# Hybrid layer: chunked RWKV recurrence, differential attention and MLP

A Trainium2 kernel in Tile, and a series of changes to it. Each change is traced through the code, then its result is given.

The input is normalised, transposed and split into F32R high and low parts; projections on TensorE accumulate in PSUM, first for differential attention and then for the recurrence. The recurrence runs in four groups of two head pairs over `NC` = 9 chunks of `C` = 64 tokens. `prepare` and `products` build `eC`, `AR`, `GR` and `KB`, `inverse` builds `TT`, `chain` carries the state from chunk to chunk in the `suv` tiles and writes `Yg`, and `finish` normalises, gates and stores to `or_d`. The output projections and the MLP follow. Engines are ordered by the reads and writes of each tile, and tiles of one tag rotate through a fixed number of slots, for example two for `tt`.

## The inputs

The reference program's inputs, by name, type and shape:

~~~text
x: float32 [1, 512, 1024]
meta_tokens: float32 [16, 1024]
norm_mix_w: float32 [1, 1024]
w_in: float32 [1, 1024, 8480]
rwkv_mu: float32 [1, 3360]
rwkv_w0: float32 [1, 1024]
rwkv_w2: float32 [1, 64, 1024]
rwkv_a0: float32 [1, 1024]
rwkv_a2: float32 [1, 64, 1024]
rwkv_g2: float32 [1, 160, 1024]
rwkv_k_k: float32 [1, 1024]
rwkv_k_a: float32 [1, 1024]
rwkv_r_k: float32 [1, 16, 64]
rwkv_ln_w: float32 [1, 1024]
rwkv_ln_b: float32 [1, 1024]
rwkv_w_o: float32 [1, 1024, 1024]
diff_lq1: float32 [1, 64]
diff_lk1: float32 [1, 64]
diff_lq2: float32 [1, 64]
diff_lk2: float32 [1, 64]
diff_subln_w: float32 [1, 128]
diff_w_o: float32 [1, 1024, 1024]
w_out: float32 [1, 1024, 1024]
norm_mlp_w: float32 [1, 1024]
mlp_w1: float32 [1, 1024, 4096]
mlp_w2: float32 [1, 4096, 1024]
final_norm_w: float32 [1024]
~~~

## The kernel

This version passes the check below. Parts that the changes do not touch are left out, as marked.

~~~python
import math
from contextlib import ExitStack
import numpy as np
import concourse.bass as bass
import concourse.tile as tile
from concourse import mybir
from concourse._compat import with_exitstack
F32 = mybir.dt.float32
F32R = mybir.dt.float32r
BF16 = mybir.dt.bfloat16
AF = mybir.ActivationFunctionType
ALU = mybir.AluOpType
AX = mybir.AxisListType
PSUM = bass.MemoryType.PSUM
DRAM = bass.MemoryType.DRAM
P = 128
D = 1024
NT = D // P
S = 512
M = 16
T = S + M
TH = T // 2
PT = 576
PH = PT // 2
OFF = PT - T
NC = 9
C = 64
DFF = 4 * D
C_W = 3072
C_Q = 3360
C_G = 6432
EXPC = math.exp(-0.5)
LAM0 = 0.8 - 0.6 * math.exp(-0.3 * 0)
NORM_EPS = 1e-5
ROOT = 32.0
GN_EPS = 64e-5
R_NM, R_MU, R_W0, R_A0, R_KK, R_KA, R_RK, R_LW, R_LB, R_NF, R_SUB = 0, 8, 35, 43, 51, 59, 67, 75, 83, 91, 99
NROW = 100
K_ID, K_MSK, K_BLK, K_RST, K_CAU, K_COS, K_SIN = 0, 128, 193, 321, 385, 513, 513 + 528
KN = K_SIN + 528
# ... lines 41 to 55 left out
FILL_BEFORE = (48, 128, 208, 288)
FILL_INV, FILL_X, FILL_U, FILL_S = 3, 2, 1, 2
N_GATES = 384
@with_exitstack
def hybrid_layer(ctx: ExitStack, tc: tile.TileContext, ins, out):
    nc = tc.nc
    const = ctx.enter_context(tc.tile_pool(name="const", bufs=1))
    wpool = ctx.enter_context(tc.tile_pool(name="wpool", bufs=2))
    dram = ctx.enter_context(tc.tile_pool(name="dram", bufs=1, space=DRAM))
    wtiles = {}
    def load_raw(w, k0, nk, c0, ncol, pool, tag, bufs):
        t = pool.tile([P, nk * ncol], F32, tag=tag, name=tag, bufs=bufs)
        v = t.rearrange("p (k c) -> p k c", k=nk)
        nc.sync.dma_start(out=v, in_=w[k0 * P:(k0 + nk) * P, c0:c0 + ncol].rearrange("(k p) c -> p k c", p=P))
        return v
    def weights(w, k0, nk, c0, ncol, how=None, lo_eng=None):
        pool, tag, per, nraw, nsp = how or wtiles["how"]
        out = []
        for k in range(0, nk, per):
            hi, lo = split(load_raw(w, k0 + k, per, c0, ncol, pool, tag + "raw", nraw), pool, tag, lo_eng, nsp)
            out += [(hi[:, i, :], lo[:, i, :]) for i in range(per)]
        return out
    def split(src, pool, tag, lo_eng=None, bufs=2):
        n = math.prod(src.shape[1:])
        hi, lo = (pool.tile([P, n], F32R, tag=tag + x, name=tag + x, bufs=bufs) for x in ("hi", "lo"))
        if len(src.shape) == 3:
            hi, lo = (x.rearrange("p (a b) -> p a b", b=src.shape[-1]) for x in (hi, lo))
        split_to(src, hi, lo, lo_eng)
        return hi, lo
    def split_to(src, hi, lo, lo_eng=None):
        nc.scalar.activation(out=hi, in_=src, func=AF.Copy)
        (lo_eng or nc.vector).tensor_tensor(out=lo, in0=src, in1=hi.bitcast(F32), op=ALU.subtract)
    def mm(o, l, r, start, stop):
        return nc.tensor.matmul(o, lhsT=l, rhs=r, start=start, stop=stop)
    def mm3(outs, l_hi, l_lo, r_hi, r_lo, start, stop):
        for ps, cs in outs:
            mm(ps, l_hi, r_hi[:, cs], start, False)
        for ps, cs in outs:
            mm(ps, l_hi, r_lo[:, cs], False, False)
        for ps, cs in outs:
            mm(ps, l_lo, r_hi[:, cs], False, stop)
    p0stack = ExitStack()
    p0 = p0stack.enter_context(tc.tile_pool(name="p0", bufs=2))
    xt = []
    for i in range(4):
        t = p0.tile([P, D], F32, tag="xt", name="xt", bufs=4)
        nc.sync.dma_start(out=t, in_=ins["x"][0, P * i:P * (i + 1), :])
        xt.append(t)
    mt = p0.tile([M, D], F32, name="mt", bufs=1)
    nc.sync.dma_start(out=mt, in_=ins["meta_tokens"])
    kc = const.tile([P, K_BLK], F32, name="kc")
    nc.sync.dma_start(out=kc, in_=ins["consts"][:, 0:K_BLK])
    kt = p0.tile([P, K_CAU - K_BLK], F32, name="kt", bufs=1)
    nc.sync.dma_start(out=kt, in_=ins["consts"][:, K_BLK:K_CAU])
    ident = kc[:, K_ID:K_ID + P]
    m_str = kc[:, K_MSK:K_MSK + C]
    m_inc = kc[:, K_MSK + 1:K_MSK + 1 + C]
    blk_r = const.tile([P, P], F32R, name='blk_r')
    nc.scalar.activation(out=blk_r, in_=kt[:, 0:P], func=AF.Copy)
    blk = blk_r.bitcast(F32)
    rst = const.tile([P, PT], BF16, name='rst')
    nc.vector.tensor_copy(rst.rearrange('p (a b) -> p a b', b=C), kt[:, P:P + C].unsqueeze(1).to_broadcast((P, NC, C)))
    ldc = const.tile([P, 1], F32, name="ldc")
    nc.vector.memset(ldc, -0.5 * EXPC)
    halfs = const.tile([P, 16], F32, name="halfs")
    nc.vector.memset(halfs, -0.5)
    par = const.tile([P, NROW], F32, name="par")
    par2 = const.tile([P, R_RK], F32, name="par2")
    lam = const.tile([P, 1], F32, name="lam")
    hstack = ExitStack()
    with tc.using_default_side("right"):
        hpool = hstack.enter_context(tc.tile_pool(name="hpool", bufs=1))
    h_hi = [hpool.tile([P, T], F32R, tag=f"hh{k}", name=f"hh{k}") for k in range(NT)]
    h_lo = [hpool.tile([P, T], F32R, tag=f"hl{k}", name=f"hl{k}") for k in range(NT)]
    def inv_root(st, n):
        nc.vector.tensor_scalar(out=st, in0=st, scalar1=1.0 / D, scalar2=NORM_EPS, op0=ALU.mult, op1=ALU.add)
        nc.gpsimd.tensor_tensor(out=st, in0=st, in1=halfs[:n, 0:1], op=ALU.pow)
    psf = ctx.enter_context(tc.tile_pool(name="psf", bufs=1, space=PSUM))
    pstack = ExitStack()
    psj = pstack.enter_context(tc.tile_pool(name="psj", bufs=1, space=PSUM))
    with p0stack, tc.tile_pool(name="ps0", bufs=4, space=PSUM) as ps0:
        rows = p0.tile([P, P], F32, name="rows", bufs=1)
        nc.vector.memset(rows, 0.0)
        def row(r, n, ap):
            nc.sync.dma_start(out=rows[r:r + n, 0:ap.shape[-1]], in_=ap)
        def vec(name):
            a = ins[name]
            while len(a.shape) > 1 and name != "rwkv_r_k":
                a = a[0]
            if name == "rwkv_r_k":
                a = a[0].rearrange("h d -> (h d)")
            return a
# ... lines 148 to 155 left out
        for t, n in [(t, P) for t in xt] + [(mt, M)]:
            sq = p0.tile([P, D], F32, tag="sq", name="sq")
            rs = p0.tile([P, 1], F32, tag="rs", name="rs", bufs=5)[:n]
# ... lines 159 to 161 left out
        def turned(j):
            ps = ps0.tile([P, S], F32, tag="tp", name="tp")
            for i in range(4):
                nc.tensor.transpose(out=ps[:, P * i:P * (i + 1)], in_=xt[i][:, P * j:P * (j + 1)], identity=ident)
            return ps
        tps = [turned(j) for j in range(3)]
        pp = ps0.tile([P, P], F32, tag="tp", name="pp")
        nc.tensor.transpose(out=pp, in_=rows, identity=ident)
        nc.vector.tensor_copy(par, pp[:, 0:NROW])
        nc.vector.tensor_scalar(out=par2[:, R_MU:R_MU + 27], in0=par[:, R_MU:R_MU + 27], scalar1=-1.0, scalar2=1.0, op0=ALU.mult, op1=ALU.add)
        nc.vector.tensor_scalar(out=par2[:, R_W0:R_W0 + 16], in0=par[:, R_W0:R_W0 + 16], scalar1=0.5, scalar2=None, op0=ALU.mult)
        nc.vector.tensor_scalar(out=par2[:, R_KA:R_KA + 8], in0=par[:, R_KA:R_KA + 8], scalar1=0.5, scalar2=None, op0=ALU.mult)
        nc.vector.tensor_scalar(out=par2[:, R_KK:R_KK + 8], in0=par[:, R_KA:R_KA + 8], scalar1=-0.5, scalar2=1.0, op0=ALU.mult, op1=ALU.add)
        nc.vector.tensor_scalar(out=par2[:, 0:1], in0=par[:, R_SUB:R_SUB + 1], scalar1=LAM0 - 1.0, scalar2=None, op0=ALU.mult)
        pm = ps0.tile([P, NT, M], F32, tag="pm", name="pm", bufs=1)
        for j in range(NT):
            nc.tensor.transpose(out=pm[:, j, :], in_=mt[:, P * j:P * (j + 1)], identity=ident[0:M, 0:M])
        for j in range(NT):
            ps = tps[j] if j < 3 else turned(j)
            w = par[:, R_NM + j:R_NM + j + 1]
            for dst, src in ((slice(M, T), ps), (slice(0, M), pm[:, j, :])):
                nc.scalar.activation(out=h_hi[j][:, dst], in_=src, func=AF.Copy, scale=w)
                nc.vector.scalar_tensor_tensor(out=h_lo[j][:, dst], in0=src, scalar=w, in1=h_hi[j][:, dst].bitcast(F32), op0=ALU.mult, op1=ALU.subtract)
        lq = p0.tile([P, 4, 64], F32, name="lq", bufs=1)
        for i, name in enumerate(("diff_lq1", "diff_lk1", "diff_lq2", "diff_lk2")):
            nc.sync.dma_start(out=lq[:, i, :], in_=vec(name).partition_broadcast(P))
        lp = p0.tile([P, 2, 64], F32, name="lp", bufs=1)
        l2 = p0.tile([P, 2], F32, name="l2", bufs=1)
# ... lines 190 to 195 left out
    SMALL = (wpool, "w", 4, 2, 2)
    full = slice(0, S)
    HALVES = (slice(0, TH), slice(TH, T))
    w_in = ins["w_in"][0]
    od_d = dram.tile([P, NT, S], F32, name="od_d")
    or_d = dram.tile([P, NT, S], F32, name="or_d")
    wtiles["how"] = SMALL
    with tc.using_default_side("right"):
        gpool = hstack.enter_context(tc.tile_pool(name="gpool", bufs=1))
        early = hstack.enter_context(tc.tile_pool(name="early", bufs=1))
    th_d = dram.tile([P, 2 * NT, S], F32, name="th_d")
    with tc.tile_pool(name="pa", bufs=2) as pa, tc.tile_pool(name="psa", bufs=2, space=PSUM) as psa:
        def bank_a(tag, bufs, shape=(P, S)):
            return (psj if tag == "pj" else psa).tile(list(shape), F32, tag=tag, name=tag, bufs=bufs)
        ka = pa.tile([P, KN - K_CAU], F32, name="ka", bufs=1)
        nc.sync.dma_start(out=ka, in_=ins["consts"][:, K_CAU:KN])
        ones = pa.tile([P, 1], F32, name="ones", bufs=1)
        nc.vector.memset(ones, 1.0)
        rope = ka[:, K_COS - K_CAU:KN - K_CAU].rearrange("p (a t) -> p a t", a=2)
        cau = pa.tile([P, P], BF16, name="cau", bufs=1)
        nc.vector.tensor_copy(cau, ka[:, 0:P])
        idb = pa.tile([P, P], BF16, name="idb", bufs=1)
        nc.vector.tensor_copy(idb, ident)
        def proj_a(c0, dst):
            ws = weights(w_in, 0, NT, c0, P)
            outs = [(bank_a("pj", 2, (P, TH)), h) for h in HALVES]
            for k in range(NT):
                mm3(outs, *ws[k], h_hi[k], h_lo[k], k == 0, k == NT - 1)
            for ps, cs in outs:
                nc.scalar.activation(out=dst[:, cs], in_=ps, func=AF.Copy)
        def heads(hp):
            qk = []
            for a in range(2):
                for h in range(2):
                    c0 = C_Q + a * D + P * (2 * hp + h)
                    x = pa.tile([P, T], F32, tag="qk", name="qk", bufs=5)
# ... lines 232 to 241 left out
            xx = pa.tile([P, T], F32, tag="xx", name="xx", bufs=1)
            yy = pa.tile([P, T], F32, tag="yy", name="yy", bufs=1)
# ... lines 244 to 258 left out
            for h in range(2):
                vf = pa.tile([P, T], F32, tag="vf", name="vf", bufs=1)
                proj_a(C_Q + 2 * D + P * (2 * hp + h), vf)
                vh = pa.tile([P, 4, P], F32R, tag="vh", name="vh", bufs=4)
                vl = pa.tile([P, 4, P], F32R, tag="vl", name="vl", bufs=4)
# ... lines 264 to 275 left out
        UP, DOWN = slice(0, 64), slice(64, 128)
        def queries(x):
            out = []
            for s, (r, o) in enumerate(((UP, DOWN), (DOWN, UP))):
                t = pa.tile([P, S], F32R, tag=f"q{s}", name=f"q{s}", bufs=4)
                nc.scalar.activation(out=t[r], in_=x[r, M:T], func=AF.Copy)
                nc.gpsimd.tensor_tensor(out=t[o], in0=x[r, M:T], in1=t[r].bitcast(F32), op=ALU.subtract)
                out.append(t)
            return out
        def keys(x):
            lo = pa.tile([P, T], F32R, tag="klo", name="klo", bufs=3)
            out = []
            for s, (r, o) in enumerate(((UP, DOWN), (DOWN, UP))):
                t = pa.tile([P, T], F32R, tag=f"k{s}", name=f"k{s}", bufs=4)
                nc.scalar.activation(out=t[r], in_=x[r], func=AF.Copy)
                nc.vector.tensor_copy(t[o], t[r].bitcast(F32))
                nc.vector.tensor_tensor(out=lo[r], in0=x[r], in1=t[r].bitcast(F32), op=ALU.subtract)
                out.append(t)
            return *out, lo
        def scores(sc, q, k, i, s, c0, c1, stop):
            r = slice(64 * s, 64 * s + 64)
            qc = slice(P * i, P * (i + 1))
            mm(sc, q[s][:, qc], k[s][:, c0:c1], True, False)
            mm(sc, q[s][r, qc], k[2][r, c0:c1], False, stop)
        def softmax(q, k, i, s):
            w = M + P * (i + 1)
            cuts = ((0, w),) if w <= S else ((0, TH), (TH, T))
            p = pa.tile([P, T], F32, tag="p", name="p", bufs=6)
            mx = pa.tile([P, 2], F32, tag="mx", name="mx", bufs=4)
            rs = pa.tile([P, 2], F32, tag="rs", name="rs", bufs=4)
# ... lines 306 to 321 left out
        def attend(q, k, v, before):
            vh, vl, vm = v
            ops = bank_a("o", 1)
            r0 = pa.tile([P, 4], F32, tag="r0", name="r0", bufs=3)
            for half in range(2):
# ... lines 327 to 329 left out
                for i in (2 * half, 2 * half + 1):
                    w = M + P * (i + 1)
                    (pa0, s0), (pa1, s1) = softmax(q, k, i, 0), softmax(q, k, i, 1)
                    rc = pa.tile([P, 1], F32, tag="rc", name="rc", bufs=4)
# ... lines 334 to 341 left out
                ath = pa.tile([P, 4 * 256], F32R, tag="ath", name="ath", bufs=2)
                atl = pa.tile([P, 4 * 256], F32R, tag="atl", name="atl", bufs=2)
# ... lines 344 to 368 left out
            of = pa.tile([P, S], F32, tag="of", name="of", bufs=2)
            nc.scalar.activation(out=of, in_=ops, func=AF.Copy)
            return of, r0
        def head_scale(of, r0):
            osq = pa.tile([P, S], F32, tag="osq", name="osq", bufs=1)
# ... lines 374 to 377 left out
            rn = pa.tile([P, 4], F32, tag="rn", name="rn", bufs=2)
# ... lines 379 to 383 left out
            rb = pa.tile([P, S], F32, tag="osq", name="rb", bufs=1).rearrange("p (a b) -> p a b", a=4)
            nc.scalar.activation(out=rb, in_=rn.unsqueeze(2).to_broadcast((P, 4, P)), func=AF.Copy)
            return rb
        def head_norm(hd, of, rb):
            pn = bank_a("sm", 2)
            for i in range(4):
                nc.tensor.transpose(out=pn[:, P * i:P * (i + 1)], in_=rb[:, i, :], identity=ident)
            nc.vector.scalar_tensor_tensor(out=of, in0=pn, scalar=par2[:, 0:1], in1=of, op0=ALU.mult, op1=ALU.mult)
            nc.sync.dma_start(out=od_d[:, hd, :], in_=of)
        vms = [pa.tile([P, P], F32R, tag=f"vm{i}", name=f"vm{i}", bufs=1) for i in range(4)]
        am = pa.tile([P, 256], F32R, name="am", bufs=1)
# ... lines 395 to 404 left out
    with tc.tile_pool(name="pd", bufs=1) as pd_, tc.tile_pool(name="pe", bufs=1) as pe_, tc.tile_pool(name="pr", bufs=1) as pr_, tc.tile_pool(name="psg", bufs=2, space=PSUM) as psg, tc.tile_pool(name="psr", bufs=2, space=PSUM) as psr:
        def bank_r(tag, bufs):
            return (psg if tag == "gm" else psr).tile([P, S], F32, tag=tag, name=tag, bufs=bufs)
        def pj():
            return psj.tile([P, S], F32, tag="pj", name="pj", bufs=2)
        def sm():
            return bank_r("sm", 2)
        def py():
            return bank_r("py", 1)
        def gm():
            return bank_r("gm", 2)
        def cv(t):
            return t.rearrange("p (c t) -> p c t", t=C)
        def proj_r(c0, mc, dst, m=P):
# ... lines 419 to 427 left out
            for ps, cs in zip(pss, halves):
                n = cs.stop - cs.start
                sh = early.tile([P, TH + 1], F32, tag="sh", name="sh", bufs=2)
# ... lines 431 to 438 left out
        cen = pr_.tile([P, P], F32, name="cen")
        nc.vector.scalar_tensor_tensor(out=cen, in0=blk, scalar=-1.0 / C, in1=ident, op0=ALU.mult, op1=ALU.add)
        wa = early.tile([P, PT], F32, tag="ks", name="wa", bufs=2)
        twice = [early.tile([P, PT], F32R, name=n) for n in ("w_hi", "a_hi")]
        wa_lo = early.tile([P, PT], F32R, name="wa_lo")
# ... lines 444 to 451 left out
        g_hi, g_lo, g_end = (early.tile([P, S], F32R, name=n) for n in ("g_hi", "g_lo", "g_end"))
        for i, m in enumerate((P, 32)):
            g = early.tile([P, S], F32, tag="rsh", name="g", bufs=4)[:m]
# ... lines 455 to 463 left out
        def gates():
            for m in range(2 * NT):
                ps = psf.tile([P, S], F32, tag="fil", name="fil")
                ws = weights(w_in, 0, NT, C_G + P * m, P, (gpool, "g", 2, 2, 2), nc.gpsimd)
                cs = slice(M, T)
                for k, (whi, wlo) in enumerate(ws):
# ... lines 470 to 474 left out
                    if k == NT - 1:
                        th = gpool.tile([P, S], F32, tag="th", name="th", bufs=1)
# ... lines 477 to 481 left out
        def fill(n):
            quota[0] += n
            for _ in range(n):
                next(gate, None)
        def fill_to(n):
            fill(max(n - quota[0], 0))
        def group(grp):
            G = {"k": [], "v": [], "r": [], "n": grp}
            for name, shape in (("AR", (NC, 2, 3, C)), ("GR", (NC - 1, 2, 2, C)), ("KB", (2, 2, NC - 1, C))):
                G[name] = (pr_ if grp % 2 else pd_).tile([P] + list(shape), F32, tag=name, name=name)
            G["ND"] = pe_.tile([P, 16, 2, 32], F32, tag="ND", name="ND")
            G["N21"] = pe_.tile([P, NC, 2, 32], F32, tag="N21", name="N21", bufs=1)
            G["eC"] = pr_.tile([P, 2, NC], F32, tag="eC", name="eC", bufs=2)
            nc.gpsimd.memset(G["ND"][:, NC:16, :, :], 0.0)
            return G
        def project(grp, pr, G, which):
            ct = 2 * grp + pr
            if which == "r":
                t = dst = early.tile([P, S], F32, tag="rsh", name="rsh", bufs=4)
            else:
                t = early.tile([P, PT], F32, tag=which + "s", name=which + "s", bufs=4 if which == "v" else 2)
                nc.gpsimd.memset(t[:, 0:OFF], 0.0)
                dst = t[:, OFF:PT]
            a = "rkv".index(which)
            proj_r(a * D + P * ct, R_MU + 8 * a + ct, dst)
            G[which].append(t)
        def prepare(grp, pr, G):
# ... lines 509 to 511 left out
            def col(r, t=par):
                return t[:, r + ct:r + ct + 1]
            def temp(name):
                return pr_.tile([P, 640], F32, tag="tt", name=name, bufs=2)
            kk = pd_.tile([P, PT], F32, tag="kk", name="kk", bufs=1)
# ... lines 517 to 523 left out
            nrm = pe_.tile([P, 5, 2], F32, tag="nrm", name="nrm", bufs=2)
            nc.vector.tensor_scalar(out=nrm, in0=ps[:, 0:10].rearrange("p (a b) -> p a b", b=2), scalar1=1e-24, scalar2=None, op0=ALU.max)
            nc.gpsimd.tensor_tensor(out=nrm, in0=nrm, in1=halfs[:, 0:10].rearrange("p (a b) -> p a b", b=2), op=ALU.pow)
            def part_n():
                nrb = temp("nrb").rearrange("p (a b c) -> p a b c", a=5, b=2)
                nc.scalar.activation(out=nrb, in_=nrm.unsqueeze(3).to_broadcast((P, 5, 2, C)), func=AF.Copy, scale=-1.0)
                pk = gm()
                for b in range(4):
                    nc.tensor.transpose(out=pk[:, P * b:P * (b + 1)], in_=nrb[:, b, :, :], identity=ident)
                nc.vector.tensor_tensor(out=kk[:, 0:S], in0=pk, in1=kk[:, 0:S], op=ALU.mult)
                pk = gm()
                nc.tensor.transpose(out=pk[:, 0:C], in_=nrb[64:128, 4, :, :], identity=ident[64:128, 64:128])
                nc.vector.tensor_tensor(out=kk[:, S:PT], in0=pk[:, 0:C], in1=kk[:, S:PT], op=ALU.mult)
            raw = pr_.tile([P, 2, P], F32, tag="raw", name="raw")
# ... lines 538 to 540 left out
            w2 = pe_.tile([P, 2, P], F32R, tag="w2", name="w2")
# ... lines 542 to 545 left out
            def low_rank(a, dst, bias):
                r = slice(64 * a, 64 * a + 64)
                for i in range(2):
                    ps = gm()[:, 0:PH]
                    mm(ps, w2[:, a, :], twice[a][:, PH * i:PH * (i + 1)], True, False)
                    mm(ps, w2[r, a, :], wa_lo[r, PH * i:PH * (i + 1)], False, True)
                    nc.scalar.activation(out=dst[:, PH * i:PH * (i + 1)], in_=ps, func=AF.Tanh, scale=0.5, bias=bias)
            def part_l():
                ld = pd_.tile([P, PT], F32, tag="ld", name="ld", bufs=1)
                low_rank(0, ld, col(R_W0, par2))
                nc.scalar.activation(out=ld, in_=ld, func=AF.Identity, scale=-0.5 * EXPC, bias=ldc)
                L = temp("L")[:, 0:PT]
                nc.vector.tensor_tensor_scan(L, rst, ld, 0.0, ALU.mult, ALU.add)
                E = pd_.tile([P, NC, C + 1], F32, tag="E", name="E")
                nc.gpsimd.memset(E[:, :, 0:1], 1.0)
                nc.scalar.activation(out=E[:, :, 1:C + 1], in_=cv(L), func=AF.Exp)
                nc.scalar.activation(out=ld, in_=L, func=AF.Exp, scale=-1.0)
                nc.gpsimd.tensor_copy(G["eC"][:, pr, :], E[:, :, C])
                return ld, E
            ld, E = part_l()
            part_n()
            BK = pe_.tile([P, NC, 2, C], F32, tag="BK", name="BK", bufs=1)
            av = temp("av")[:, 0:PT]
            low_rank(1, av, col(R_A0, par2))
            t = temp("t")[:, 0:PT]
            nc.scalar.activation(out=t, in_=av, func=AF.Identity, scale=col(R_KA, par2), bias=col(R_KK, par2))
            nc.vector.tensor_tensor(out=BK[:, :, 1, :], in0=cv(t), in1=cv(ks), op=ALU.mult)
            nc.scalar.activation(out=av, in_=av, func=AF.Identity, scale=-0.5, bias=halfs[:, 0:1])
            nc.vector.tensor_tensor(out=BK[:, :, 0, :], in0=cv(av), in1=cv(kk), op=ALU.mult)
            return BK, kk, ld, E
        def masked(out, ps, m, n):
            nc.vector.tensor_tensor(out=out, in0=ps, in1=m.unsqueeze(1).to_broadcast((out.shape[0], n, m.shape[-1])), op=ALU.mult)
        def products(grp, pr, G, BK, kk, ld, E):
            ct = 2 * grp + pr
            ND, N21 = G["ND"], G["N21"]
            kkv, ei, rs = cv(kk), cv(ld), G["r"][pr]
            AR, GR, KB = G["AR"], G["GR"], G["KB"]
            for r, q in ((slice(0, 64), 0), (slice(64, 128), 2)):
                nc.vector.tensor_tensor(out=AR[r, :, pr, q, :], in0=kkv[r], in1=E[r, :, 0:C], op=ALU.mult)
            nc.vector.tensor_tensor(out=AR[:, 1:NC, pr, 1, :], in0=cv(rs), in1=E[:, 1:NC, 1:C + 1], op=ALU.mult)
            nc.vector.scalar_tensor_tensor(out=cv(rs), in0=cv(rs), scalar=par[:, R_RK + ct:R_RK + ct + 1], in1=BK[:, 1:NC, 1, :], op0=ALU.mult, op1=ALU.mult)
            nc.vector.tensor_tensor(out=BK, in0=BK, in1=ei.unsqueeze(2).to_broadcast((P, NC, 2, C)), op=ALU.mult)
            b0, b1 = slice(0, 32), slice(32, 64)
            for h in range(2):
# ... lines 590 to 592 left out
                for c0 in (1, 5):
                    cs = slice(c0, c0 + 4)
                    ps = gm().rearrange("p (c b t) -> p c b t", c=4, b=2)
                    for c in range(4):
                        mm(ps[:, c, :, :], BK[r, c0 + c, :, :], AR[r, c0 + c, pr, h:h + 2, :], True, True)
                    nc.scalar.activation(out=ND[ra, cs, pr, :], in_=ps[b0, :, h, 0:32], func=AF.Copy)
                    nc.scalar.activation(out=ND[rb, cs, pr, :], in_=ps[b1, :, h, 32:64], func=AF.Copy)
                    nc.scalar.activation(out=N21[ra, cs, pr, :], in_=ps[b0, :, h, 32:64], func=AF.Copy)
                    masked(AR[rk, cs, pr, 2 * h, :], ps[64:128, :, h, :], m_str[64:128], 4)
                    masked(GR[:, c0 - 1:c0 + 3, pr, h, :], ps[:, :, 1 - h, :], m_inc, 4)
                p0 = gm()[:, 0:C]
                mm(p0, BK[r, 0, :, :], AR[r, 0, pr, 2 * h, :], True, True)
                nc.scalar.activation(out=ND[ra, 0, pr, :], in_=p0[b0, 0:32], func=AF.Copy)
                nc.scalar.activation(out=ND[rb, 0, pr, :], in_=p0[b1, 32:64], func=AF.Copy)
                nc.scalar.activation(out=N21[ra, 0, pr, :], in_=p0[b0, 32:64], func=AF.Copy)
                nc.vector.tensor_tensor(out=AR[rk, 0, pr, 2 * h, :], in0=p0[64:128], in1=m_str[64:128], op=ALU.mult)
            for h in range(2):
                r = slice(64 * h, 64 * h + 64)
                ps = gm()
                for c in range(NC - 1):
                    nc.tensor.transpose(out=ps[:, C * c:C * (c + 1)], in_=BK[r, c, :, :], identity=ident[r, r])
                nc.scalar.activation(out=KB[:, h, pr, :, :], in_=cv(ps), func=AF.Copy)
        def inverse(G):
            n = 2 * NC
            TT = G["TT"] = pr_.tile([P, n, C], F32, tag="TT", name="TT")
            NDu = G["ND"].rearrange("p c r t -> p (c r) t")
            N2u = G["N21"].rearrange("p c r t -> p (c r) t")
            Dm, Tm = (pe_.tile([P, 32, 32], F32, tag="s4", name=x, bufs=3) for x in ("Dm", "Tm"))
            tmp = pe_.tile([P, 256], F32, tag="tmp", name="tmp")
            nc.gpsimd.memset(Tm, 0.0)
            nc.gpsimd.memset(Tm.rearrange("p a b -> p (a b)")[:, 0:1024:33], 1.0)
            nc.vector.transpose(out=Dm, in_=NDu.rearrange("p u t -> p t u"))
            for j in range(31):
                m, w = 31 - j, j + 1
                tv = tmp[:, 0:m * w].rearrange("p (a b) -> p a b", a=m)
                nc.vector.tensor_tensor(out=tv, in0=Dm[:, j + 1:32, j:j + 1].to_broadcast((P, m, w)), in1=Tm[:, j:j + 1, 0:w].to_broadcast((P, m, w)), op=ALU.mult)
                nc.vector.tensor_tensor(out=Tm[:, j + 1:32, 0:w], in0=Tm[:, j + 1:32, 0:w], in1=tv, op=ALU.add)
            T1 = pe_.tile([P, 32, 32], F32, tag="s4", name="T1", bufs=3)
            nc.vector.transpose(out=T1.rearrange("p u s -> p s u"), in_=Tm.rearrange("p t s -> p s t"))
            Td = pe_.tile([P, 32, 32], F32, tag="s4", name="Td", bufs=3)
            nc.vector.transpose(out=Td.rearrange("p u t -> p t u"), in_=Tm)
            for q in (1, 3, 0, 2):
                r = slice(32 * q, 32 * q + 32)
                o = 32 * (q % 2)
                nc.scalar.activation(out=TT[r, :, o:o + 32], in_=Td[r, 0:n, :], func=AF.Copy)
                if q % 2:
                    nc.gpsimd.memset(TT[r, :, 0:32], 0.0)
            fill_to(FILL_BEFORE[G["n"]])
            for u0 in range(0, n, 6):
                us = range(u0, u0 + 6)
                pb = pe_.tile([P, 192], F32, tag="pb", name="pb")
                ps = sm()[:, 0:192]
                for h in range(2):
                    r = slice(64 * h, 64 * h + 32)
                    r2 = slice(64 * h + 32, 64 * h + 64)
                    for u in us:
                        mm(ps[r2, 32 * (u - u0):32 * (u - u0) + 32], N2u[r, u, :], T1[r, u, :], True, True)
                fill(FILL_INV)
                nc.scalar.activation(out=pb[32:64], in_=ps[32:64], func=AF.Copy)
                nc.vector.tensor_copy(pb[96:128], ps[96:128])
                ps = sm()[:, 0:192]
                for h in range(2):
                    r = slice(64 * h, 64 * h + 32)
                    r2 = slice(64 * h + 32, 64 * h + 64)
                    for u in us:
                        mm(ps[r, 32 * (u - u0):32 * (u - u0) + 32], pb[r2, 32 * (u - u0):32 * (u - u0) + 32], TT[r2, u, 32:64], True, True)
                fill(FILL_INV)
                pv = ps.rearrange("p (u t) -> p u t", t=32)
                nc.scalar.activation(out=TT[0:32, u0:u0 + 6, 32:64], in_=pv[0:32], func=AF.Copy)
                nc.vector.tensor_copy(TT[64:96, u0:u0 + 6, 32:64], pv[64:96])
        def chain(G):
            AR, GR, KB, TT, eC = (G[x] for x in ("AR", "GR", "KB", "TT", "eC"))
            Yg = G["Yg"] = pr_.tile([P, 2, 4, 2, C], F32, tag="Yg", name="Yg")
            def rd(ps):
                return ps[:, 0:2 * C].rearrange("p (r d) -> p r d", r=2)
            def values(c, n):
                pv = py()
                for pr in range(2):
                    mm(pv[0:C * n, P * pr:P * (pr + 1)], G["v"][pr][:, C * c:C * (c + n)], cen, True, True)
                ts = []
                for i in range(n):
                    t = pr_.tile([P, 2, 2, 2, C], F32, tag="suv", name="suv", bufs=3)
                    pvv = pv[C * i:C * (i + 1), 0:256].rearrange("p (r h d) -> p h r d", r=2, h=2)
                    for h in range(2):
                        nc.scalar.activation(out=t[64 - 64 * h:128 - 64 * h, 0, h], in_=pvv[:, h], func=AF.Copy)
                    nc.scalar.activation(out=t[64:128, 1], in_=pvv, func=AF.Copy)
                    ts.append(t)
                return ts
            todo = values(0, 1)
            nxt = todo.pop(0)
            todo += values(1, 2)
            nc.gpsimd.memset(nxt[0:64, 0, 0], 0.0)
            nc.gpsimd.memset(nxt[64:128, 0, 1], 0.0)
            for c in range(NC):
                suv = nxt
                px = sm()
                for pr in range(2):
                    for h in range(2):
                        mm(px[64 * h:64 * h + 64, C * pr:C * (pr + 1)], AR[:, c, pr, 2 * h, :], suv[:, 0, h, pr, :], True, True)
                x1 = pr_.tile([P, 2, C], F32, tag="x1", name="x1")
                fill(FILL_X)
                nc.scalar.activation(out=x1, in_=rd(px), func=AF.Copy)
                pu = sm()
                for pr in range(2):
                    for h in range(2):
                        r = slice(64 * h, 64 * h + 64)
                        mm(pu[r, C * pr:C * (pr + 1)], TT[r, 2 * c + pr, :], x1[r, pr, :], True, True)
                fill(FILL_U)
                nc.scalar.activation(out=suv[0:64, 1, 0], in_=rd(pu)[0:64], func=AF.Copy)
                nc.vector.tensor_copy(suv[0:64, 1, 1], rd(pu)[64:128])
                if c < NC - 1:
                    nxt = todo.pop(0)
                    pS = sm()
                    for h in range(2):
                        r = slice(64 * h, 64 * h + 64)
                        for pr in range(2):
                            o = pS[r, C * pr:C * (pr + 1)]
                            mm(o, ident[r, r], suv[r, 0, h, pr, :], True, False)
                            mm(o, KB[:, h, pr, c, :], suv[:, 1, h, pr, :], False, True)
                    fill(FILL_S)
                    nc.vector.tensor_tensor(out=nxt[0:64, 0, 0], in0=rd(pS)[0:64], in1=eC[0:64, :, c].unsqueeze(2).to_broadcast((64, 2, C)), op=ALU.mult)
                    for pr in range(2):
                        nc.scalar.activation(out=nxt[64:128, 0, 1, pr, :], in_=pS[64:128, C * pr:C * (pr + 1)], func=AF.Copy, scale=eC[64:128, pr, c:c + 1])
                if c > 0:
                    t0 = 64 * ((c - 1) % 2)
                    for h in range(2):
                        r = slice(64 * h, 64 * h + 64)
                        ps = py()
                        for pr in range(2):
                            o = ps[t0:t0 + 64, C * pr:C * (pr + 1)]
                            mm(o, AR[r, c, pr, 1, :], suv[r, 0, h, pr, :], True, False)
                            mm(o, GR[:, c - 1, pr, h, :], suv[:, 1, h, pr, :], False, True)
                        nc.scalar.activation(out=Yg[t0:t0 + 64, :, (c - 1) // 2, h, :], in_=rd(ps)[t0:t0 + 64], func=AF.Copy)
                if c % 2 and c + 2 < NC:
                    todo += values(c + 2, 2)
        def finish(grp, G):
            Yg = G["Yg"]
            yv = Yg.rearrange("p r c h d -> p (r c h) d")
            var = pr_.tile([P, 16], F32, tag="var", name="var")
            def norm(i, n):
                for j in range(0, n, 8):
                    o = 8 * i + j
                    ysq = pr_.tile([P, 640], F32, tag="tt", name="ysq", bufs=2)[:, 0:S].rearrange("p (a b) -> p a b", b=C)
                    nc.scalar.activation(out=ysq, in_=yv[:, o:o + 8, :], func=AF.Square)
                    nc.vector.tensor_reduce(out=var[:, o:o + 8], in_=ysq, axis=AX.X, op=ALU.add)
                v = var[:, 8 * i:8 * i + n]
                nc.vector.tensor_scalar(out=v, in0=v, scalar1=1.0 / C, scalar2=GN_EPS, op0=ALU.mult, op1=ALU.add)
                nc.gpsimd.tensor_tensor(out=v, in0=v, in1=halfs[:, 0:n], op=ALU.pow)
            def scaled(i, n):
                y = yv[:, 8 * i:8 * i + n, :]
                nc.vector.tensor_tensor(out=y, in0=y, in1=var[:, 8 * i:8 * i + n].unsqueeze(2).to_broadcast((P, n, C)), op=ALU.mult)
            def bonus(pr):
                ps = py()
                r = G["r"][pr]
                hi = pr_.tile([P, 640], F32R, tag="tt", name="bhi", bufs=2)[:, 0:S]
                nc.scalar.activation(out=hi, in_=r, func=AF.Copy)
                lo = pr_.tile([P, 640], F32R, tag="tt", name="blo", bufs=2)[:, 0:S]
                nc.vector.tensor_tensor(out=lo, in0=r, in1=hi.bitcast(F32), op=ALU.subtract)
                mm(ps, blk_r, hi, True, False)
                mm(ps, blk_r, lo, False, True)
                nc.vector.tensor_tensor(out=r, in0=ps, in1=G["v"][pr][:, C:PT], op=ALU.mult)
                return r
            def gate_weights(pr):
                ct = 2 * grp + pr
                g2 = ins["rwkv_g2"][0, :, P * ct:P * (ct + 1)]
                raw = pr_.tile([P, 2, P], F32, tag="raw", name="raw")
                nc.sync.dma_start(out=raw[:, 0, :], in_=g2[0:P, :])
                for q in range(4):
                    nc.sync.dma_start(out=raw[32 * q:32 * q + 32, 1, :], in_=g2[P:160, :])
                g2h = pr_.tile([P, 2, P], F32R, tag="g2h", name="g2h")
                g2l = pr_.tile([P, P], F32R, tag="g2l", name="g2l")
                nc.scalar.activation(out=g2h, in_=raw, func=AF.Copy)
                nc.vector.tensor_tensor(out=g2l, in0=raw[:, 0, :], in1=g2h[:, 0, :].bitcast(F32), op=ALU.subtract)
                nc.vector.tensor_tensor(out=g2h[64:96, 1, :], in0=raw[64:96, 1, :], in1=g2h[64:96, 1, :].bitcast(F32), op=ALU.subtract)
                return g2h, g2l
            gw = gate_weights(0)
            norm(0, 8)
            norm(1, 8)
            bvs = [bonus(pr) for pr in range(2)]
            for pr in range(2):
                ct = 2 * grp + pr
                scaled(pr, 8)
                ps = sm()
                for i in range(4):
                    nc.tensor.transpose(out=ps[:, P * i:P * (i + 1)], in_=Yg[:, pr, i, :, :], identity=ident)
                yf = pr_.tile([P, 640], F32, tag="tt", name="yf", bufs=2)[:, 0:S]
                nc.scalar.activation(out=yf, in_=ps, func=AF.Identity, scale=par[:, R_LW + ct:R_LW + ct + 1], bias=par[:, R_LB + ct:R_LB + ct + 1])
                nc.vector.tensor_tensor(out=yf, in0=yf, in1=bvs[pr], op=ALU.add)
                g2h, g2l = gw or gate_weights(pr)
                gw = None
                ps = py()
                mm3([(ps, full)], g2h[:, 0, :], g2l, g_hi, g_lo, True, False)
                mm(ps, g2h[0:96, 1, :], g_end[0:96, :], False, True)
                nc.vector.tensor_tensor(out=yf, in0=ps, in1=yf, op=ALU.mult)
                nc.sync.dma_start(out=or_d[:, ct, :], in_=yf)
        old = None
        for grp in range(4):
            G = group(grp)
# ... lines 791 to 803 left out
    def stat(ps, w, act):
        for k in range(NT):
            mm3([(ps, full)], *w[k], act[k][0], act[k][1], k == 0, k == NT - 1)
        return ps
    wc0, wc = (ctx.enter_context(tc.tile_pool(name=n, bufs=1)) for n in ("wc0", "wc"))
    with tc.using_default_side("right"):
        px = ctx.enter_context(tc.tile_pool(name="px", bufs=1))
        px2 = ctx.enter_context(tc.tile_pool(name="px2", bufs=1))
    NE = 21
    slots = [0, 0]
    def slot(name="x", right=False):
        i = slots[right] % (16 if right else 32)
        slots[right] += 1
        pool = px if right else wc0 if i < 16 else wc if i < NE else px2 if i < NE + 4 else wc2
        return pool.tile([P, S], F32R, tag=f"x{i}", name=f"{name}{i}")
    def ready(ap, pool=None):
        t = (pool or wc).tile([P, S], F32, tag="rl", name="rl", bufs=2 if pool else 3)
        if ap is not None:
            nc.sync.dma_start(out=t, in_=ap)
        return t
    def branch(ap, pool=None):
        hi, lo = slot(), slot()
        split_to(ready(ap, pool), hi, lo)
        return hi, lo
    od = [branch(od_d[:, k, :], wc0) for k in range(NT)]
    banks = [psf] * 1
    for name, n in (("psd", 2), ("pse", 2), ("psh", 3)):
        banks += [ctx.enter_context(tc.tile_pool(name=name, bufs=1, space=PSUM))] * n
    turn = [3]
    def bank(i=None):
        if i is None:
            i = turn[0] % 8
            turn[0] += 1
        return banks[i].tile([P, S], F32, tag=f"b{i}" if i else "fil", name=f"b{i}")
    for m in range(NT):
# ... lines 839 to 841 left out
        th = ready(th_d[:, NT + m, :], wc0)
        nc.vector.scalar_tensor_tensor(out=th, in0=th, scalar=1.0, in1=ps, op0=ALU.add, op1=ALU.mult)
        nc.sync.dma_start(out=th_d[:, NT + m, :], in_=th)
    wc2 = ctx.enter_context(tc.tile_pool(name="wc2", bufs=1))
# ... lines 846 to 868 left out
    with tc.using_default_side("right"):
        pd = ctx.enter_context(tc.tile_pool(name="pd2", bufs=1))
    res = []
    for i in range(4):
        t = pd.tile([P, D], F32, tag=f"res{i}", name=f"res{i}")
        nc.sync.dma_start(out=t, in_=ins["x"][0, P * i:P * (i + 1), :])
        res.append(t)
    def moving(w, k0, nk, lhs, evac, apart=False):
        for c in range(2):
            acc = [bank() for _ in range(4)]
            ws = weights(w, k0, nk, 512 * c, 512, (wc2, "w", 2, 3, 2))
            def step(i, k):
                (hi, lo), (whi, wlo) = lhs[k], ws[k]
                ts = slice(P * i, P * (i + 1))
                mm(acc[i], hi[:, ts], whi, k == 0, False)
                mm(acc[i], hi[:, ts], wlo, False, False)
                mm(acc[i], lo[:, ts], whi, False, k == nk - 1)
# ... lines 886 to 893 left out
    sums = pd.tile([P, 2, 4, 2], F32, name="sums")
    def add_res(i, c, ps):
        o = res[i][:, 512 * c:512 * (c + 1)]
        nc.vector.tensor_tensor(out=o, in0=ps, in1=o, op=ALU.add)
    def final(i):
        rs = scale_of(1, i)
        for c in range(2):
            cs = slice(512 * c, 512 * (c + 1))
            y = ys[i][:, cs]
            if c:
                nc.scalar.activation(out=y, in_=y, func=AF.Copy, scale=rs)
            else:
                nc.vector.tensor_scalar(out=y, in0=y, scalar1=rs, scalar2=None, op0=ALU.mult)
            nc.sync.dma_start(out=out[0, P * i:P * (i + 1), cs], in_=y)
# ... lines 908 to 922 left out
    def scale_of(n, i):
        o = sums[:, n, i, 0:1]
        nc.vector.tensor_scalar(out=o, in0=o, scalar1=sums[:, n, i, 1:2], scalar2=D * NORM_EPS, op0=ALU.add, op1=ALU.add)
        nc.gpsimd.tensor_tensor(out=o, in0=o, in1=halfs[:, 0:1], op=ALU.pow)
        return o
    moving(ins["w_out"][0], 0, NT, mg, add_res_sum(0), True)
    hn = []
    for i in range(4):
        t = pd.tile([P, D], F32, tag="hn", name="hn", bufs=4)
# ... lines 932 to 944 left out
    fw = pd.tile([P, D], F32, name="fw")
    nc.sync.dma_start(out=fw, in_=ins["final_norm_w"].partition_broadcast(P))
    ys = [pd.tile([P, D], F32, tag="hn", name="ys", bufs=4) for _ in range(4)]
# ... lines 948 to 959 left out
_INS = ["x", "meta_tokens", "norm_mix_w", "w_in", "rwkv_mu", "rwkv_w0", "rwkv_w2", "rwkv_a0", "rwkv_a2", "rwkv_g2",
        "rwkv_k_k", "rwkv_k_a", "rwkv_r_k", "rwkv_ln_w", "rwkv_ln_b", "rwkv_w_o", "diff_lq1", "diff_lk1", "diff_lq2",
        "diff_lk2", "diff_subln_w", "diff_w_o", "w_out", "norm_mlp_w", "mlp_w1", "mlp_w2", "final_norm_w"]
def kernel(**inputs):
# ... lines 964 to 970 left out
    for name, a in host.items():
        arrays[f"in_{name}_dram"] = a
        aps[name] = nc.dram_tensor(f"in_{name}_dram", a.shape, mybir.dt.from_np(a.dtype), kind="ExternalInput").ap()
    out = nc.dram_tensor("out_0_dram", (1, S, D), F32, kind="ExternalOutput").ap()
# ... lines 975 to 979 left out
~~~

## The check

Each version is built for the chip and then run in the instruction-level simulator with its race detector on. The run must end, and the outputs must be finite and agree with the reference within bounds. A version can fail by a data race (a PSUM bank conflict among them), a semaphore race, a deadlock, NaN or inf, wrong values, a read of memory that it has not written, or a refusal by the build. The simulator fills memory that was never written with NaN and refuses most reads of bytes that still belong to an earlier tile. Tile gives a tile its slot at its first write; tiles of one tag take their slots in the order in which the code first writes them, while other ready work may be reordered; a deadlock over slots is found when the kernel is built.

## Change 1, to the kernel above

~~~diff
--- before.py
+++ after.py
@@ -606,11 +606,13 @@
                 nc.scalar.activation(out=ND[rb, 0, pr, :], in_=p0[b1, 32:64], func=AF.Copy)
                 nc.scalar.activation(out=N21[ra, 0, pr, :], in_=p0[b0, 32:64], func=AF.Copy)
                 nc.vector.tensor_tensor(out=AR[rk, 0, pr, 2 * h, :], in0=p0[64:128], in1=m_str[64:128], op=ALU.mult)
+            De = pr_.tile([P, 640], F32, tag="tt", name="De", bufs=2)[:, 0:S].rearrange("p (c k) -> p c k", k=C)
             for h in range(2):
                 r = slice(64 * h, 64 * h + 64)
+                nc.gpsimd.tensor_tensor(out=De[r], in0=ident[r, r].unsqueeze(1).to_broadcast((C, NC - 1, C)), in1=G["eC"][r, pr, 0:NC - 1].unsqueeze(2).to_broadcast((C, NC - 1, C)), op=ALU.mult)
                 ps = gm()
                 for c in range(NC - 1):
-                    nc.tensor.transpose(out=ps[:, C * c:C * (c + 1)], in_=BK[r, c, :, :], identity=ident[r, r])
+                    mm(ps[:, C * c:C * (c + 1)], BK[r, c, :, :], De[r, c, :], True, True)
                 nc.scalar.activation(out=KB[:, h, pr, :, :], in_=cv(ps), func=AF.Copy)
         def inverse(G):
             n = 2 * NC
@@ -662,7 +664,7 @@
                 nc.vector.tensor_copy(TT[64:96, u0:u0 + 6, 32:64], pv[64:96])
         def chain(G):
             AR, GR, KB, TT, eC = (G[x] for x in ("AR", "GR", "KB", "TT", "eC"))
-            Yg = G["Yg"] = pr_.tile([P, 2, 4, 2, C], F32, tag="Yg", name="Yg")
+            Yg = G["Yg"] = pr_.tile([P, 2, NC - 1, C], F32, tag="Yg", name="Yg")
             def rd(ps):
                 return ps[:, 0:2 * C].rearrange("p (r d) -> p r d", r=2)
             def values(c, n):
@@ -678,6 +680,7 @@
                     nc.scalar.activation(out=t[64:128, 1], in_=pvv, func=AF.Copy)
                     ts.append(t)
                 return ts
+            rows = (slice(0, 64), slice(64, 128))
             todo = values(0, 1)
             nxt = todo.pop(0)
             todo += values(1, 2)
@@ -703,31 +706,34 @@
                 if c < NC - 1:
                     nxt = todo.pop(0)
                     pS = sm()
-                    for h in range(2):
-                        r = slice(64 * h, 64 * h + 64)
-                        for pr in range(2):
-                            o = pS[r, C * pr:C * (pr + 1)]
-                            mm(o, ident[r, r], suv[r, 0, h, pr, :], True, False)
-                            mm(o, KB[:, h, pr, c, :], suv[:, 1, h, pr, :], False, True)
+                    for pr in range(2):
+                        for h in range(2):
+                            mm(pS[rows[h], C * pr:C * (pr + 1)], KB[:, h, pr, c, :], suv[:, 1, h, pr, :], True, True)
                     fill(FILL_S)
-                    nc.vector.tensor_tensor(out=nxt[0:64, 0, 0], in0=rd(pS)[0:64], in1=eC[0:64, :, c].unsqueeze(2).to_broadcast((64, 2, C)), op=ALU.mult)
+                    if c == 0:
+                        nc.vector.tensor_copy(nxt[0:64, 0, 0], rd(pS)[0:64])
+                        nc.scalar.activation(out=nxt[64:128, 0, 1], in_=rd(pS)[64:128], func=AF.Copy)
+                    else:
+                        for h, r in enumerate(rows):
+                            nc.vector.tensor_tensor(out=nxt[r, 0, h], in0=rd(pS)[r], in1=Sd[r], op=ALU.add)
+                    if c < NC - 2:
+                        Sd = pr_.tile([P, 2, C], F32, tag="Sd", name="Sd")
+                        for h, r in enumerate(rows):
+                            nc.vector.tensor_tensor(out=Sd[r], in0=nxt[r, 0, h], in1=eC[r, :, c + 1].unsqueeze(2).to_broadcast((C, 2, C)), op=ALU.mult)
+                if c > 0:
+                    ps = py()
                     for pr in range(2):
-                        nc.scalar.activation(out=nxt[64:128, 0, 1, pr, :], in_=pS[64:128, C * pr:C * (pr + 1)], func=AF.Copy, scale=eC[64:128, pr, c:c + 1])
-                if c > 0:
-                    t0 = 64 * ((c - 1) % 2)
-                    for h in range(2):
-                        r = slice(64 * h, 64 * h + 64)
-                        ps = py()
-                        for pr in range(2):
-                            o = ps[t0:t0 + 64, C * pr:C * (pr + 1)]
-                            mm(o, AR[r, c, pr, 1, :], suv[r, 0, h, pr, :], True, False)
-                            mm(o, GR[:, c - 1, pr, h, :], suv[:, 1, h, pr, :], False, True)
-                        nc.scalar.activation(out=Yg[t0:t0 + 64, :, (c - 1) // 2, h, :], in_=rd(ps)[t0:t0 + 64], func=AF.Copy)
+                        o = slice(C * pr, C * (pr + 1))
+                        for h, r in enumerate(rows):
+                            mm(ps[r, o], AR[r, c, pr, 1, :], suv[r, 0, h, pr, :], True, False)
+                        for h, r in enumerate(rows):
+                            mm(ps[r, o], GR[:, c - 1, pr, h, :], suv[:, 1, h, pr, :], False, True)
+                    nc.scalar.activation(out=Yg[:, :, c - 1, :], in_=rd(ps), func=AF.Copy)
                 if c % 2 and c + 2 < NC:
                     todo += values(c + 2, 2)
         def finish(grp, G):
             Yg = G["Yg"]
-            yv = Yg.rearrange("p r c h d -> p (r c h) d")
+            yv = Yg.rearrange("p r c d -> p (r c) d")
             var = pr_.tile([P, 16], F32, tag="var", name="var")
             def norm(i, n):
                 for j in range(0, n, 8):
@@ -773,8 +779,9 @@
                 ct = 2 * grp + pr
                 scaled(pr, 8)
                 ps = sm()
-                for i in range(4):
-                    nc.tensor.transpose(out=ps[:, P * i:P * (i + 1)], in_=Yg[:, pr, i, :, :], identity=ident)
+                for c in range(NC - 1):
+                    for r in (slice(0, 64), slice(64, 128)):
+                        mm(ps[r, C * c:C * (c + 1)], Yg[r, pr, c, :], ident[r, r], True, True)
                 yf = pr_.tile([P, 640], F32, tag="tt", name="yf", bufs=2)[:, 0:S]
                 nc.scalar.activation(out=yf, in_=ps, func=AF.Identity, scale=par[:, R_LW + ct:R_LW + ct + 1], bias=par[:, R_LB + ct:R_LB + ct + 1])
                 nc.vector.tensor_tensor(out=yf, in0=yf, in1=bvs[pr], op=ALU.add)
~~~

The change multiplies `eC` into `KB` through `De`, carries the decayed state in `Sd`, and stores `Yg` with heads on separate partition halves. Two things are to be checked: whether each new state in `nxt` receives every `eC` factor exactly once, and whether the interleaved accumulation groups in `ps` and the new `Yg` layout deliver each head's rows to `finish` intact.

`De` holds `eC` of chunk c on its diagonal and zeros elsewhere, so `mm(ps[:, C * c:C * (c + 1)], BK[r, c, :, :], De[r, c, :], True, True)` gives `KB` one factor of `eC`, and `pS` arrives decayed. `Sd`, written in trip c as `nxt` times `eC` of chunk c + 1, is added in trip c + 1: trips 0 to 6 write it, trips 1 to 7 read it. Trip 0 copies `pS` alone, since the starting state was memset to zero. Each term is scaled once.

In `ps`, head 0 writes partitions 0–63 and head 1 writes 64–127. The Trainium skill's PSUM page states that a starting matmul clears written bits only on the quadrants it writes, so the two open groups stay apart; the second `pr` starts after both groups of the first have closed.

The copy puts head h, token t on partition 64h + t. `finish` reduces over d inside that row, and its 16 matmuls per `pr` move d to partition 64h + d, column 64c + t, covering all 512 columns.

Verdict: it passes the check.

Result: the version passed the check.

## Change 2, to the kernel above

~~~diff
--- before.py
+++ after.py
@@ -606,11 +606,13 @@
                 nc.scalar.activation(out=ND[rb, 0, pr, :], in_=p0[b1, 32:64], func=AF.Copy)
                 nc.scalar.activation(out=N21[ra, 0, pr, :], in_=p0[b0, 32:64], func=AF.Copy)
                 nc.vector.tensor_tensor(out=AR[rk, 0, pr, 2 * h, :], in0=p0[64:128], in1=m_str[64:128], op=ALU.mult)
+            De = pr_.tile([P, 640], F32, tag="tt", name="De", bufs=2)[:, 0:S].rearrange("p (c k) -> p c k", k=C)
             for h in range(2):
                 r = slice(64 * h, 64 * h + 64)
+                nc.gpsimd.tensor_tensor(out=De[r], in0=ident[r, r].unsqueeze(1).to_broadcast((C, NC - 1, C)), in1=G["eC"][r, pr, 0:NC - 1].unsqueeze(2).to_broadcast((C, NC - 1, C)), op=ALU.mult)
                 ps = gm()
                 for c in range(NC - 1):
-                    nc.tensor.transpose(out=ps[:, C * c:C * (c + 1)], in_=BK[r, c, :, :], identity=ident[r, r])
+                    mm(ps[:, C * c:C * (c + 1)], BK[r, c, :, :], De[r, c, :], True, True)
                 nc.scalar.activation(out=KB[:, h, pr, :, :], in_=cv(ps), func=AF.Copy)
         def inverse(G):
             n = 2 * NC
~~~

The change replaces the transposes that produce `KB` with matmuls against `De`, a diagonal built from `ident` and `eC`, and leaves `chain` as it is. Two things are to be checked: whether the contribution of `KB` to `nxt` is multiplied by `eC` exactly once, and whether `De` can take a `tt` slot and keep it until its last matmul has read it.

`De[r, c, :]` is diagonal with `eC` of chunk c, so each entry of `KB` is an entry of `BK` already multiplied by `eC`. `chain` sums into `pS` the old state, through `ident[r, r]`, and `KB` against `suv[:, 1, h, pr, :]`. It then scales the whole sum: `eC[0:64, :, c]` for partitions 0–63, `scale=eC[64:128, pr, c:c + 1]` for 64–127. The old state gets one factor, and the `KB` term gets `eC` squared.

The extra factor is in general not near one. `ld` is -0.5 · `EXPC` · (tanh + 1), never positive, and `L` accumulates it over 64 tokens; at tanh zero `eC` is exp(-19.4), about 4e-9. What a chunk adds to such a channel of the state nearly vanishes.

`De` can take a `tt` slot once the multiplies into `BK` have read `av` and `t`, and it keeps it until its sixteenth matmul. That place holds. The wrong state starts in trip 0 and feeds `px` and `Yg` from trip 1, the first chunk of output tokens. Through `or_d` it reaches the output with wrong values.

Verdict: it gives wrong values.

Result: the version gave wrong values.

~~~text
output 0 (1, 512, 1024): relative error 2.414e-01 (under 2e-2 is asked for); farthest at (0, 257, 816): 2.495804786682129 for 20.121469497680664
~~~

## Change 3, on top of change 1

~~~diff
--- before.py
+++ after.py
@@ -606,13 +606,11 @@
                 nc.scalar.activation(out=ND[rb, 0, pr, :], in_=p0[b1, 32:64], func=AF.Copy)
                 nc.scalar.activation(out=N21[ra, 0, pr, :], in_=p0[b0, 32:64], func=AF.Copy)
                 nc.vector.tensor_tensor(out=AR[rk, 0, pr, 2 * h, :], in0=p0[64:128], in1=m_str[64:128], op=ALU.mult)
-            De = pr_.tile([P, 640], F32, tag="tt", name="De", bufs=2)[:, 0:S].rearrange("p (c k) -> p c k", k=C)
             for h in range(2):
                 r = slice(64 * h, 64 * h + 64)
-                nc.gpsimd.tensor_tensor(out=De[r], in0=ident[r, r].unsqueeze(1).to_broadcast((C, NC - 1, C)), in1=G["eC"][r, pr, 0:NC - 1].unsqueeze(2).to_broadcast((C, NC - 1, C)), op=ALU.mult)
                 ps = gm()
                 for c in range(NC - 1):
-                    mm(ps[:, C * c:C * (c + 1)], BK[r, c, :, :], De[r, c, :], True, True)
+                    nc.tensor.transpose(out=ps[:, C * c:C * (c + 1)], in_=BK[r, c, :, :], identity=ident[r, r])
                 nc.scalar.activation(out=KB[:, h, pr, :, :], in_=cv(ps), func=AF.Copy)
         def inverse(G):
             n = 2 * NC
~~~

The change removes `De` and produces `KB` again by transposing `BK` with `ident`, leaving the rewritten `chain` and `finish` in place. Two things are to be checked: whether `KB` carries the scaling that the additions of `pS` and `Sd` into `nxt` assume, and whether the transposes write every column of `ps` that the copy into `KB` reads.

`products` multiplies `BK` by `ei`, which is exp(-`L`), and the transposes carry that into `KB` unchanged. In `chain`, `nxt` is `rd(pS)`, plus `Sd` after trip 0, and only `Sd` contains `eC`. The `KB` term therefore keeps exp(-`L`) without the closing exp(`L`) that would hold it at or below one. With `ld` at -0.303 per token, its value at tanh zero, each token's term is too large by exp(19.4), about 2.7e8; a faster-decaying channel exceeds that.

The eight transposes per head each write 128 partitions by 64 columns, so all 512 columns read by the copy into `KB` are filled. That place holds.

The excess compounds. `px` contracts all 64 channels of a head, so a state inflated in a fast channel spreads through `suv[:, 1, h, pr, :]` into slow ones, whose small decay lets the next trip multiply it by a fast channel's exp(-`L`) again. `Yg` reads this state. In `norm(0, 8)` the activation with `func=AF.Square` takes 512 elements of `Yg` per partition; magnitudes above 1.8e19 square past the fp32 limit of 3.4e38 and become inf.

Verdict: it produces NaN or inf.

Result: the version produced NaN or inf.

~~~text
NonfiniteError: dt.float32@Yg_4831_set:[[1024, 128], [1, 512]]_acted has 16634 nonfinite elements, 25.3814697265625%
~~~
